# A change to a kernel

A Trainium2 kernel in raw Bass for eight cores. Each change is traced through the code before it is run; then its result is given, and at the end why.

## The inputs

From the reference program:

~~~python
D_MODEL = 1024
BATCH = 2
SEQ = 16384
DEPTH = 1
N_MEM = 256
D_FF = 2816
D_CONV = D_MODEL
CONV_WIDTH = 31
D_SGU = D_MODEL
SGU_GROUPS = 4
CHUNK = 128
X_HEADS = 4
X_HEAD_DIM = D_MODEL // X_HEADS
D_IN = 2 * D_CONV + 2 * D_SGU + 2 * D_MODEL
EPS_RMS = 1e-6
EPS_LN = 1e-5
def setup_inputs(seed: int = 0) -> dict:
    key = jax.random.key(seed)
    ks = jax.random.split(key, 32)
    def dense(k, shape, fan_in):
        return jax.random.normal(k, shape, jnp.float32) * (fan_in ** -0.5)
    def gain(k, shape):
        return 1.0 + 0.02 * jax.random.normal(k, shape, jnp.float32)
    def small(k, shape):
        return 0.02 * jax.random.normal(k, shape, jnp.float32)
    L = DEPTH
    return {
        "x": jax.random.normal(ks[0], (BATCH, SEQ, D_MODEL), jnp.float32),
        "mem": jax.random.normal(ks[1], (BATCH, N_MEM, D_MODEL), jnp.float32),
        "ffn1_norm": gain(ks[2], (L, D_MODEL)),
        "ffn1_w_gu": dense(ks[3], (L, D_MODEL, 2 * D_FF), D_MODEL),
        "ffn1_w_down": dense(ks[4], (L, D_FF, D_MODEL), D_FF),
        "mix_norm": gain(ks[5], (L, D_MODEL)),
        "w_in": dense(ks[6], (L, D_MODEL, D_IN), D_MODEL),
        "b_in": small(ks[7], (L, D_IN)),
        "conv_w": dense(ks[8], (L, CONV_WIDTH, D_CONV), CONV_WIDTH),
        "conv_b": small(ks[9], (L, D_CONV)),
        "conv_ln_g": gain(ks[10], (L, D_CONV)),
        "conv_ln_b": small(ks[11], (L, D_CONV)),
        "w_a_out": dense(ks[12], (L, D_CONV, D_MODEL), D_CONV),
        "sgu_ln_g": gain(ks[13], (L, D_SGU)),
        "sgu_ln_b": small(ks[14], (L, D_SGU)),
        "sgu_w": dense(ks[15], (L, SGU_GROUPS, CHUNK, CHUNK), CHUNK),
        "sgu_b": gain(ks[16], (L, SGU_GROUPS, CHUNK)),
        "w_b_out": dense(ks[17], (L, D_SGU, D_MODEL), D_SGU),
        "w_out": dense(ks[18], (L, D_MODEL, D_MODEL), D_MODEL),
        "xattn_norm": gain(ks[19], (L, D_MODEL)),
        "mem_norm": gain(ks[20], (L, D_MODEL)),
        "w_q": dense(ks[21], (L, D_MODEL, D_MODEL), D_MODEL),
        "w_kv": dense(ks[22], (L, D_MODEL, 2 * D_MODEL), D_MODEL),
        "w_o": dense(ks[23], (L, D_MODEL, D_MODEL), D_MODEL),
        "ffn2_norm": gain(ks[24], (L, D_MODEL)),
        "ffn2_w_gu": dense(ks[25], (L, D_MODEL, 2 * D_FF), D_MODEL),
        "ffn2_w_down": dense(ks[26], (L, D_FF, D_MODEL), D_FF),
        "final_norm": gain(ks[27], (D_MODEL,)),
    }
~~~

## The kernel

This version passes the check below. Parts that the changes do not touch are left out, as marked.

~~~python
import contextlib
import numpy as np
import concourse.bass as bass
import concourse.mybir as mybir
from concourse.bass_utils import run_bass_kernel_spmd
F32 = mybir.dt.float32
BF16 = mybir.dt.bfloat16
AF = mybir.ActivationFunctionType
ALU = mybir.AluOpType
AX = mybir.AxisListType
P = 128
D = 1024
DC = 8
DFF = 2816
FC = 22
TT = 512
NMEM = 256
HALO = 32
NCORES = 8
SEQ = 16384
SLOT_ELEMS = 4096
NSLOT = 7
EPS_RMS = 1e-6
EPS_LN = 1e-5
V_G_FFN1, V_G_MIX, V_G_XAT, V_G_MEM, V_G_FFN2, V_G_FIN = 0, 8, 16, 24, 32, 40
V_BIN = 48
V_CONVB, V_CLNG, V_CLNB = 96, 104, 112
V_SLNG = 120
V_SLNB = V_SLNG + 8
V_HMASK = V_SLNB + 8
NV = V_HMASK + 1
NBANK = 6
NSQ = 6
POOL_FROM = 2
NTF = 4
NST = 3
STW = TT + HALO
def gate_up(tag):
    return [("gu", "gu" + tag, jj) for jj in range(11)]
def down(tag):
    return [("down", "dn" + tag, c) for c in range(DC)]
class Count:
    def __init__(self):
        self.n = {}
    def up(self, name, by=1):
        self.n[name] = self.n.get(name, 0) + by
        return self.n[name]
    def at(self, name):
        return self.n.get(name, 0)
class Tables:
    def __init__(self, NT):
        self.plan, self.done_at = [], []
        self.bank, self.tf, self.sq, self.rs, self.conv = [], [], [], [], []
        self.padd = []
        self.n = Count()
        self.norm(("xn_rdy", self.n.up("xn_rdy", DC)))
        for i in range(4):
            self.stage([("cols", "wkv", i)], "kv_rdy", 4)
        self.each("wst_rdy", 1)
        self.each("b2_rdy", 1)
        for i in range(2):
            self.stage([("cols", "wq", i)], "mk_rdy", 8)
        self.halo_norm("xh1_rdy")
        self.norm(("xn1_rdy", self.n.up("xn1_rdy", DC)))
        self.norm(("xn_rdy", self.n.up("xn_rdy", DC)))
        for i in range(2):
            self.stage([("cols", "wo", i)], "mk_rdy", 8)
        self.begin = []
        for it in range(NT):
            self.begin.append(len(self.plan))
            if it == 0:
                self.ffn_pair()
            elif it > 1:
                self.ffn("1")
            if it != 1:
                self.norm(None, it >= POOL_FROM)
                here = len(self.rs) - 1
            if it == 0:
                self.halo_norm("xh2_rdy")
            self.glu(halo=it == 0)
            self.rs[here] = ("at_rdy", self.n.at("at_rdy"))
            self.mixer(it)
            self.norm(None)
            self.attention()
            self.norm(None, it >= POOL_FROM)
            here = len(self.rs) - 1
            if 0 < it < NT - 1:
                self.norm(("xn1_rdy", self.n.up("xn1_rdy", DC)), it >= POOL_FROM)
            self.ffn("2", raw=True)
            self.rs[here] = ("h_rdy", self.n.at("h_rdy"))
            if it == 0:
                self.norm(None)
                here = len(self.rs) - 1
            self.norm(("y_rdy", self.n.up("y_rdy", DC)), it >= POOL_FROM)
        self.begin += 2 * [len(self.plan)]
        self.loads = []
        loads = Count()
        for w in range(len(self.plan)):
            self.loads.append(loads.up((w % NSLOT, self.cast(w))))
    def cast(self, w):
        if self.plan[w][0] == "mem":
            return False
        return w < self.begin[1] or w < self.begin[2] and self.late(w)
    def late(self, w):
        return self.plan[w][1] not in ("gu1", "dn1") and self.plan[w][2] % 2 == 1
    def stored(self, w):
        return self.cast(w) and w >= self.begin[0] and (w >= self.begin[1] or not self.late(w))
    def each(self, name, count, by=1):
        self.bank += [(name, self.n.up(name, by)) for _ in range(count)]
    def take(self, names):
        self.plan += names
        self.done_at += [None for _ in names]
    def give(self, count):
        for _ in range(count):
            self.done_at[self.done_at.index(None)] = len(self.bank)
    def stage(self, names, rdy, count):
        self.take(names)
        self.each(rdy, count)
        self.give(len(names))
    def norm(self, last, by_pool=False):
        if by_pool:
            self.padd.append((len(self.sq), self.n.at("padd")))
        for c in range(DC - 1):
            if by_pool:
                self.sq.append(("padd", self.n.up("padd") if c else self.n.at("padd") + 1))
            else:
                self.sq.append(("sq_free", self.n.up("sq_free")))
        if by_pool:
            self.n.up("padd")
        self.sq.append(("ns_full", self.n.up("ns_full")))
        self.n.up("sq_full", DC)
        self.rs.append(last)
    def halo_norm(self, rdy):
        self.sq.append(("ns_full", self.n.up("ns_full")))
        self.n.up("sq_full")
        self.rs.append((rdy, self.n.up(rdy, DC)))
    def gate(self, rdy, raw):
        full = self.n.up("tf_full")
        self.bank.append(("graw", self.n.up("graw")) if raw else ("tf_full", full))
        self.bank.append((rdy, self.n.up(rdy)))
        self.tf.append(self.bank[-1])
    def ffn(self, tag, raw=False):
        for name in gate_up(tag):
            self.take([name])
            for _ in range(2):
                self.gate("hid_rdy", raw)
            self.give(1)
        for name in down(tag):
            self.stage([name], "h_rdy", 1)
    def ffn_pair(self):
        for name in gate_up("1"):
            self.take([name])
            for _ in range(2):
                self.gate("hid_rdy", False)
            self.each("hh_rdy", 1)
            for _ in range(2):
                self.gate("hid1_rdy", False)
            self.give(1)
        for name in down("1"):
            self.take([name])
            self.each("h_rdy", 1)
            self.each("hd_rdy", 1)
            self.each("h1_rdy", 1)
            self.give(1)
    def glu(self, halo):
        for p in range(2):
            self.take([("cols", "win", p), ("cols", "win", 2 + p)])
            for _ in range(4):
                self.gate("at_rdy", True)
            if halo:
                self.each("halo_rdy", 1)
            self.give(2)
    def mixer(self, it):
        for p in range(2):
            self.stage([("cols", "win", 6 + p)], "vb_rdy", 4)
        by_pool = it >= POOL_FROM
        if by_pool:
            base = self.n.at("padd")
            self.padd.append((len(self.sq), base))
            self.n.up("padd", 2 * DC - 2)
        for p in range(2):
            self.take([("cols", "cv", p), ("cols", "win", 4 + p)])
            for c in range(4 * p, 4 * p + 4):
                last = c == DC - 1
                if by_pool and not last:
                    self.sq += [("padd", base + 2 * max(c, 1) - 1), ("padd", base + 2 * max(c, 1))]
                else:
                    self.sq.append(("sq_free", self.n.up("sq_free")))
                    self.sq.append(("stat_full", it + 1) if last else ("sq_free", self.n.up("sq_free")))
                self.each("sq_full", 1, 2)
                self.conv.append(len(self.bank))
                self.each("u_rdy", 1)
            self.give(2)
        for p in range(2):
            self.take([("cols", "win", 10 + p)])
            for _ in range(4):
                self.each("gb_rdy", 1)
                self.each("sp_rdy", 1)
            self.give(1)
        for p in range(2):
            self.stage([("cols", "wb", p)], "t2_rdy", 4)
        for p in range(2):
            self.take([("cols", "win", 8 + p), ("cols", "wa", p)])
            for _ in range(4):
                self.gate("mg_rdy", raw=False)
            self.give(2)
        for p in range(2):
            self.stage([("cols", "wout", p)], "h_rdy", 4)
    def attention(self):
        self.take([("mem", "mk", 0), ("mem", "mk", 1), ("mem", "vw", 0), ("mem", "vw", 1)])
        self.each("e_rdy", 6, 2)
        self.each("pt_rdy", 1)
        self.each("e_rdy", 1, 2)
        self.each("pt_rdy", 1)
        self.each("e_rdy", 1, 2)
        self.give(2)
        self.each("ha_rdy", 6)
        self.each("pt_rdy", 2)
        self.each("ha_rdy", 2)
        for p in range(2):
            self.each("h_rdy", 4)
            self.give(1)
def build_program(NT):
    nc = bass.Bass("TRN2", target_bir_lowering=False)
    es = contextlib.ExitStack()
    def dram_in(name, shape, dt=F32):
        return nc.dram_tensor(name, list(shape), dt, kind="ExternalInput").ap()
# ... lines 228 to 247 left out
    y_d = nc.dram_tensor("y", [NT, P, DC, TT], F32, kind="ExternalOutput").ap()
    tables = Tables(NT)
    plan, done_at = tables.plan, tables.done_at
    sids = {}
    for desc in plan[tables.begin[0]:]:
        sids.setdefault(desc, len(sids))
    scratch = nc.dram_tensor("wscratch", [len(sids), P, SLOT_ELEMS], BF16, kind="Internal").ap()
    h1dram = nc.dram_tensor("h1scratch", [P, DC, TT], F32, kind="Internal").ap()
    adram = nc.dram_tensor("ascratch", [DC, P, HALO + TT], BF16, kind="Internal")
    def sb(name, shape, dt):
        return es.enter_context(nc.sbuf_tensor("sb_" + name, list(shape), dt))
    def sem(name):
        return es.enter_context(nc.semaphore(name))
# ... lines 261 to 294 left out
    psum = [es.enter_context(nc.psum_tensor("ps%d" % i, [P, TT], F32)) for i in range(8)]
# ... lines 296 to 311 left out
    KT = hid[:, 16:20, :].rearrange("p a (b n) -> p (a b) n", n=NMEM)
    VT = hid[:, 20:24, :].rearrange("p a (b n) -> p (a b) n", n=NMEM)
    vws = [vtok[:, :, :].rearrange("p a (b n) -> p (a b) n", n=TT), xg[:, :, :]]
    c_sem = {k: sem("c_" + k) for k in ("vecs", "gate", "bvb", "mem", "xh")}
    scr_sem = [sem("scr%d" % i) for i in range(len(sids))]
    cslot_sem = [sem("cslot%d" % i) for i in range(NSLOT)]
    wslot_sem = [sem("wslot%d" % i) for i in range(NSLOT)]
# ... lines 319 to 323 left out
    S = {k: sem(k) for k in (
# ... lines 325 to 331 left out
    def hid1(j):
        if j < 8:
            return vtok[:, :, :].rearrange("p a (b n) -> p (a b) n", n=TT)[:, j, :]
        if j < 16:
            return gv[:, 2:4, :].rearrange("p a b -> p (a b)").bitcast(BF16)[:, (j - 8) * TT:(j - 7) * TT]
        return aT[:, j - 16, HALO:HALO + TT]
    def vcol(c):
        return vecs[:, c:c + 1]
    def slot_cols(s):
        return slots_t[:, s, :].rearrange("p (kc n) -> p kc n", n=512)
    def slot_conv(s):
        return slots_t[:, s, :].rearrange("p (g s n) -> p g s n", g=16, s=8)
    def slot_down(s):
        return slots_t[:, s, 0:FC * P].rearrange("p (kc n) -> p kc n", n=P)
    def slot_len(desc):
        return FC * P if desc[0] == "down" else SLOT_ELEMS
    def slot_is_free(e, w):
        v = w - NSLOT
        if v >= 0:
            e.wait_ge(S["pe_grp"], done_at[v])
            if tables.stored(v):
                e.wait_ge(scr_sem[sids[plan[v]]], 16)
    def slot_is_full(e, w):
        e.wait_ge((cslot_sem if tables.cast(w) else wslot_sem)[w % NSLOT], 16 * tables.loads[w])
    def sp_program(e):
        e.dma_start(out=vecs[:, :], in_=vecs_d[:, :]).then_inc(c_sem["vecs"], 16)
        w_n = 0
        s_n = 0
        def load(w):
            s, desc = w % NSLOT, plan[w]
            sid, ne = sids[desc], slot_len(desc)
            slot_is_free(e, w)
            e.wait_ge(scr_sem[sid], 16)
            e.dma_start(out=slots_t[:, s, 0:ne], in_=scratch[sid, :, 0:ne]).then_inc(wslot_sem[s], 16)
        def stores(upto):
            nonlocal s_n
            while s_n < upto:
                if tables.stored(s_n):
                    sid, ne = sids[plan[s_n]], slot_len(plan[s_n])
                    slot_is_full(e, s_n)
                    e.dma_start(out=scratch[sid, :, 0:ne], in_=slots_t[:, s_n % NSLOT, 0:ne]).then_inc(scr_sem[sid], 16)
                s_n += 1
        def weights(upto):
            nonlocal w_n
            while w_n < min(upto, len(plan)):
                if not tables.cast(w_n):
                    load(w_n)
                w_n += 1
                stores(w_n if w_n <= tables.begin[1] else w_n - 3)
        def stacks(it, lo, hi):
            for c in range(lo, hi):
                n = it * DC + c
                s = n % NST
                if n >= NST:
                    e.wait_ge(S["pe_grp"], tables.conv[n - NST])
                e.wait_ge(a_sem[c], 16 * (it + 1))
                for j in range(4):
                    src = bass.AP(tensor=adram, offset=c * P * STW + 1 + j, ap=[[4 * STW, 32], [1, 4 * STW - 4]])
                    e.dma_start(out=stack[32 * j:32 * j + 32, s, :, :].rearrange("p g m -> p (g m)")[:, 0:4 * STW - 4],
                                in_=src).then_inc(st_sem[s], 16)
        e.dma_start(out=gv[:, 2:4, :].rearrange("p a b -> p (a b)"), in_=mem_d[:, :]).then_inc(c_sem["mem"], 16)
        e.dma_start(out=gate_s, in_=gate_d[:, :]).then_inc(c_sem["gate"], 16)
        e.dma_start(out=lnst[:, 0, 0:DC * HALO], in_=xh_d[:, :]).then_inc(c_sem["xh"], 16)
        for i in range(2):
            e.dma_start(out=hr[:, i, :, :], in_=x_d[i]).then_inc(x_sem[i], 16)
        e.dma_start(out=bvb[:, :], in_=bvb_d[:, :]).then_inc(c_sem["bvb"], 16)
        for i in range(2):
            e.wait_ge(S["mk_rdy"], 16)
            e.dma_start(out=scratch[sids["mem", "mk", i], :, :],
                        in_=hid[:, 8 * i:8 * i + 8, :]).then_inc(scr_sem[sids["mem", "mk", i]], 16)
        for i in range(2):
            e.wait_ge(S["mk_rdy"], 8 * i + 24)
            e.dma_start(out=scratch[sids["mem", "vw", i], :, :], in_=vws[i]).then_inc(scr_sem[sids["mem", "vw", i]], 16)
        m0 = tables.begin[0] + 19
        weights(m0 + 4)
        e.wait_ge(S["h1_rdy"], DC)
        e.dma_start(out=h1dram[:, :, :], in_=hr[:, 1, :, :]).then_inc(h1_sem, 16)
        stacks(0, 0, 3)
        weights(m0 + 7)
        stacks(0, 3, 8)
        weights(m0 + 20)
        e.wait_ge(S["cs_rdy"], DC)
        e.wait_ge(h1_sem, 16)
        e.dma_start(out=hr[:, 1, :, :], in_=h1dram[:, :, :]).then_inc(x_sem[1], 16)
        weights(tables.begin[1])
        for it in range(1, NT):
            at = tables.begin[it]
            if it > 1:
                weights(at + 6 + NSLOT)
                e.wait_ge(S["y_rdy"], DC * it)
                e.dma_start(out=y_d[it - 1], in_=hr[:, (it - 1) % 2, :, :]).then_inc(y_sem, 16)
            a0 = at + (19 if it > 1 else 0) + NSLOT
            weights(a0 + 2)
            stacks(it, 0, 3)
            if it == 1:
                e.wait_ge(S["y_rdy"], DC)
                e.dma_start(out=y_d[0], in_=hr[:, 0, :, :]).then_inc(y_sem, 16)
            weights(a0 + 6)
            stacks(it, 3, 8)
            weights(a0 + 14)
            if it + 1 < NT:
                i = (it + 1) % 2
                e.wait_ge(S["cs_rdy"], DC * (it + 1))
                e.dma_start(out=hr[:, i, :, :], in_=x_d[it + 1]).then_inc(x_sem[i], 16)
            weights(tables.begin[it + 1])
        e.wait_ge(S["y_rdy"], DC * NT)
        e.dma_start(out=y_d[NT - 1], in_=hr[:, (NT - 1) % 2, :, :]).then_inc(y_sem, 16)
        e.wait_ge(y_sem, 16 * NT)
    def pool_program(e):
        def casts(lo, hi):
            for w in range(lo, hi):
                if tables.cast(w):
                    slot_is_free(e, w)
                    kind, key, j = plan[w]
                    ne = slot_len(plan[w])
                    e.dma_start(out=slots_t[:, w % NSLOT, 0:ne], in_=w_d[key][j]).then_inc(cslot_sem[w % NSLOT], 16)
        n_n = 0
        def total():
            nonlocal n_n
            first, base = tables.padd[n_n]
            n_n += 1
            for c in range(1, DC):
                e.wait_ge(S["sq_full"], first + c + 1)
                if base + c > 1:
                    e.wait_ge(S["padd"], base + c - 1)
                i = (first + c) % NSQ
                e.tensor_tensor(out=sq[:, i, :] if c == DC - 1 else pacc[:, 0, :],
                                in0=sq[:, first % NSQ, :] if c == 1 else pacc[:, 0, :],
                                in1=sq[:, i, :], op=ALU.add).then_inc(S["padd"], 1)
        def totals():
            nonlocal n_n
            first, base = tables.padd[n_n]
            n_n += 1
            for c in range(1, DC):
                for q in range(2):
                    e.wait_ge(S["sq_full"], first + 2 * c + q + 1)
                    before = base + (2 * c - 3 + q if c > 1 else 0)
                    if before:
                        e.wait_ge(S["padd"], before)
                    i = (first + 2 * c + q) % NSQ
                    e.tensor_tensor(out=sq[:, i, :] if c == DC - 1 else pacc[:, q, :],
                                    in0=sq[:, (first + q) % NSQ, :] if c == 1 else pacc[:, q, :],
                                    in1=sq[:, i, :], op=ALU.add).then_inc(S["padd"], 1)
        def centred(it, o):
            n = DC * (it - POOL_FROM)
            e.wait_ge(S["lnv_rdy"], it + 1)
            for c in range(DC):
                e.tensor_tensor(out=hr[:, o, c, :], in0=hr[:, o, c, :], in1=lnst[:, 0, :],
                                op=ALU.subtract).then_inc(S["psub"], 1)
            e.wait_ge(S["lns_rdy"], it + 1)
            for c in range(DC):
                e.wait_ge(S["psub"], n + c + 1)
                e.tensor_tensor(out=hr[:, o, c, :], in0=hr[:, o, c, :], in1=lnrs[:, :], op=ALU.mult).then_inc(S["pmul"], 1)
        casts(0, tables.begin[1])
        for it in range(NT):
            if it >= POOL_FROM:
                total()
            for c in range(DC):
                e.wait_ge(a_sem[c], 16 * (it + 1))
                e.tensor_copy(aT[:, c, 0:HALO], aT[:, c, TT:TT + HALO]).then_inc(S["halo_cp"], 1)
            if it == 0:
                casts(tables.begin[1], tables.begin[2])
            if it >= POOL_FROM:
                totals()
                centred(it, (it + 1) % 2)
                total()
                if it + 1 < NT:
                    total()
                total()
    def pe_program(e):
        k = Count()
        w_n = 0
        g_n = 0
        def bank():
            if g_n >= NBANK:
                name, count = tables.bank[g_n - NBANK]
                e.wait_ge(S[name], count)
            return psum[g_n % NBANK]
        def closed(ins):
            nonlocal g_n
            ins.then_inc(S["pe_grp"], 1)
            g_n += 1
        def slot():
            nonlocal w_n
            slot_is_full(e, w_n)
            w_n += 1
            return (w_n - 1) % NSLOT
        def norm_sum(n=TT, by_token=False):
            m, c = divmod(k.up("norm_sum") - 1, DC)
            if c == 0 and m >= 2:
                e.wait_ge(S["ln_rdy"], m - 1)
            e.wait_ge(S["sq_full"], k.up("sq_full"))
            i = (k.at("sq_full") - 1) % NSQ
            ps = psum[6 + m % 2]
            if by_token:
                for tc in range(4):
                    ins = e.matmul(ps[:, tc:tc + 1], sq[:, i, tc * P:(tc + 1) * P], ones_bf[:, 0:1],
                                   start=c == 0 and tc == 0, stop=c == DC - 1, skip_group_check=True)
            else:
                ins = e.matmul(ps[:, 0:n], ones_bf[:, :], sq[:, i, 0:n], start=c == 0, stop=c == DC - 1)
            ins.then_inc(S["ns_full" if c == DC - 1 else "sq_free"], 1)
        def pool_sum():
            m = k.up("norm_sum", DC) // DC - 1
            e.wait_ge(S["ln_rdy"], m - 1)
            first, base = tables.padd[k.up("pool_sum") - 1]
            e.wait_ge(S["padd"], base + DC - 1)
            k.up("sq_full", DC)
            e.matmul(psum[6 + m % 2][:, :], ones_bf[:, :], sq[:, (first + DC - 1) % NSQ, :],
                     start=True, stop=True).then_inc(S["ns_full"], 1)
        def halo_sum():
            m = k.up("norm_sum", DC) // DC - 1
            if m >= 2:
                e.wait_ge(S["ln_rdy"], m - 1)
            e.wait_ge(S["sq_full"], k.up("sq_full"))
            i = (k.at("sq_full") - 1) % NSQ
            for c in range(DC):
                ins = e.matmul(psum[6 + m % 2][:, 0:HALO], ones_bf[:, :], sq[:, i, c * HALO:(c + 1) * HALO],
                               start=c == 0, stop=c == DC - 1)
            ins.then_inc(S["ns_full"], 1)
        def halo_groups(views, src):
            po = bank()
            for i, (wv, cc) in enumerate(views):
                for c in range(DC):
                    ins = e.matmul(po[:, i * HALO:(i + 1) * HALO], wv[:, c, cc * P:(cc + 1) * P], src[:, c, :],
                                   start=c == 0, stop=c == DC - 1)
            closed(ins)
        def proj(wv, cc, src, n=TT, wait_for=None):
            po = bank()
            for c in range(DC):
                if wait_for:
                    e.wait_ge(S[wait_for], k.up(wait_for))
                ins = e.matmul(po[:, 0:n], wv[:, c, cc * P:(cc + 1) * P], src[:, c, 0:n],
                               start=c == 0, stop=c == DC - 1)
            closed(ins)
        def proj2(wa, ca, wb, cb, src, wait_for, n=TT):
            nonlocal g_n
            pa = bank()
            g_n += 1
            pb = bank()
            g_n -= 1
            for c in range(DC):
                e.wait_ge(S[wait_for], k.up(wait_for))
                ia = e.matmul(pa[:, 0:n], wa[:, c, ca * P:(ca + 1) * P], src[:, c, 0:n], start=c == 0, stop=c == DC - 1)
                if c == DC - 1:
                    closed(ia)
                ib = e.matmul(pb[:, 0:n], wb[:, c, cb * P:(cb + 1) * P], src[:, c, 0:n], start=c == 0, stop=c == DC - 1)
            closed(ib)
        def ffn_up_pair():
            for jj in range(11):
                wv = slot_cols(slot())
                for sub in range(2):
                    if jj == 0 and sub == 0:
                        proj2(wv, 0, wv, 2, xn1, "xn1_rdy")
                    else:
                        proj(wv, sub, xn1)
                        proj(wv, 2 + sub, xn1)
                if jj == 0:
                    e.wait_ge(S["xh1_rdy"], DC)
                halo_groups([(wv, cc) for cc in range(4)], xh1)
                if jj == 0:
                    e.wait_ge(S["xn_rdy"], k.up("xn_rdy", DC))
                for sub in range(2):
                    proj(wv, sub, xn)
                    proj(wv, 2 + sub, xn)
        def ffn_down_pair():
            for c in range(DC):
                wv = slot_down(slot())
                po = bank()
                for j in range(FC):
                    if c == 0:
                        e.wait_ge(S["hid_rdy"], k.up("hid_rdy"))
                    ins = e.matmul(po[:, :], wv[:, j, :], hid[:, j, :], start=j == 0, stop=j == FC - 1)
                closed(ins)
                po = bank()
                e.wait_ge(S["hh_rdy"], 11)
                for j in range(FC):
                    ins = e.matmul(po[:, 0:HALO], wv[:, j, :], hidh[:, j, :], start=j == 0, stop=j == FC - 1)
                closed(ins)
                po = bank()
                e.wait_ge(S["hid1_rdy"], FC)
                for j in range(FC):
                    ins = e.matmul(po[:, :], wv[:, j, :], hid1(j), start=j == 0, stop=j == FC - 1)
                closed(ins)
                if c:
                    norm_sum()
        def ffn_up(src, ready, after):
            for jj in range(11):
                wv = slot_cols(slot())
                for sub in range(2):
                    if jj == 0 and sub == 0:
                        proj2(wv, 0, wv, 2, src, ready)
                    else:
                        proj(wv, sub, src)
                        proj(wv, 2 + sub, src)
                    after(2 * jj + sub)
        def ffn_down(sums):
            for c in range(DC):
                wv = slot_down(slot())
                po = bank()
                for j in range(FC):
                    if c == 0:
                        e.wait_ge(S["hid_rdy"], k.up("hid_rdy"))
                    ins = e.matmul(po[:, :], wv[:, j, :], hid[:, j, :], start=j == 0, stop=j == FC - 1)
                closed(ins)
                for _ in range(sums[c]):
                    norm_sum()
        def glu(it, halo):
            for p in range(2):
                wvv, wvg = slot_cols(slot()), slot_cols(slot())
                for cc in range(4):
                    if p == 0 and cc == 0:
                        proj2(wvg, 0, wvv, 0, xg, "xg_rdy")
                        if it >= POOL_FROM:
                            pool_sum()
                        else:
# ... lines 647 to 655 left out
        def conv(it, c, wc):
            n = it * DC + c
            pc = bank()
            e.wait_ge(st_sem[n % NST], 64 * (n // NST + 1))
            for s in range(8):
                for g in range(4):
                    ins = e.matmul(pc[32 * g:32 * g + 32, :], wc[:, g, s, :], stack[:, n % NST, g, 4 * s:4 * s + TT],
                                   start=s == 0, stop=s == 7)
            closed(ins)
        def conv_sums(c):
            for q in range(2):
                i = k.up("sq_full") - 1
                e.wait_ge(S["sq_full"], i + 1)
                ins = e.matmul(psum[6 + q][:, :], ones_bf[:, :], sq[:, i % NSQ, :], start=c == 0, stop=c == DC - 1)
                if q == 1 and c == DC - 1:
                    ins.then_inc(S["stat_full"], 1)
                else:
                    ins.then_inc(S["sq_free"], 1)
        def pool_stats():
            first, base = tables.padd[k.up("pool_sum") - 1]
            k.up("sq_full", 2 * DC)
            for q in range(2):
                e.wait_ge(S["padd"], base + 2 * DC - 3 + q)
                ins = e.matmul(psum[6 + q][:, :], ones_bf[:, :], sq[:, (first + 2 * DC - 2 + q) % NSQ, :], start=True, stop=True)
                ins.then_inc(S["stat_full" if q else "sq_free"], 1)
        def mixer(it):
            glu(it, halo=it == 0)
            for p in range(2):
                wv = slot_cols(slot())
                for tc in range(4):
                    pv = bank()
                    for c in range(DC):
                        if p == 0 and tc == 0:
                            e.wait_ge(S["xn_rdy"], k.up("xn_rdy"))
                        ins = e.matmul(pv[:, :], xn[:, c, tc * P:(tc + 1) * P], wv[:, c, :], start=c == 0, stop=c == DC - 1)
                    closed(ins)
            e.wait_ge(S["ln_rdy"], k.at("norm_sum") // DC)
            for p in range(2):
                wc, wv = slot_conv(slot()), slot_cols(slot())
                for cc in range(4):
                    c = 4 * p + cc
                    conv(it, c, wc[:, 4 * cc:4 * cc + 4, :, :])
                    proj(wv, cc, xn)
                    if c and it < POOL_FROM:
                        conv_sums(c - 1)
            if it < POOL_FROM:
                conv_sums(DC - 1)
            for p in range(2):
                wv = slot_cols(slot())
                for cc in range(4):
                    c = 4 * p + cc
                    proj(wv, cc, xn)
                    if c == 1 and it >= POOL_FROM:
                        pool_stats()
                    pm = bank()
                    for tc in range(4):
                        if c == 0:
                            e.wait_ge(S["vtok_rdy"], k.up("vtok_rdy"))
                        ins = e.matmul(pm[:, tc * P:(tc + 1) * P], vtok[:, tc, c * P:(c + 1) * P], WsT[:, c // 2, :],
                                       start=True, stop=True)
                    closed(ins)
            for p in range(2):
                wv = slot_cols(slot())
                if p == 0:
                    proj2(wv, 0, wv, 1, hid[:, 0:8, :], "sp_rdy")
                for cc in range(2 if p == 0 else 0, 4):
                    proj(wv, cc, hid[:, 0:8, :])
            for p in range(2):
                wvg, wva = slot_cols(slot()), slot_cols(slot())
                for cc in range(4):
                    proj(wvg, cc, xn)
                    proj(wva, cc, hid[:, 8:16, :], TT, "cs_rdy" if p == 0 and cc == 0 else None)
            e.wait_ge(S["lnv_rdy"], it + 1)
            for p in range(2):
                wv = slot_cols(slot())
                if p == 0:
                    proj2(wv, 0, wv, 1, hid[:, 16:24, :], "mg_rdy")
                for cc in range(2 if p == 0 else 0, 4):
                    proj(wv, cc, hid[:, 16:24, :])
                    if 4 * p + cc >= 2:
                        norm_sum(by_token=True)
# ... lines 737 to 740 left out
            pb = bank()
            g_n -= 1
            for c in range(DC):
                if tc == 0:
                    e.wait_ge(S["xg_rdy"], k.up("xg_rdy"))
                ia = e.matmul(pa[:, :], xg[:, c, tc * P:(tc + 1) * P], mk[0][:, c, :], start=c == 0, stop=c == DC - 1)
                if c == DC - 1:
                    closed(ia)
                ib = e.matmul(pb[:, :], xg[:, c, tc * P:(tc + 1) * P], mk[1][:, c, :], start=c == 0, stop=c == DC - 1)
            closed(ib)
        def scores_last(mk):
            nonlocal g_n
            pa = bank()
            for c in range(DC):
                ins = e.matmul(pa[:, :], xg[:, c, 3 * P:4 * P], mk[0][:, c, :], start=c == 0, stop=c == DC - 1)
            closed(ins)
            g_n += 1
            pb = bank()
            g_n -= 1
            for c in range(DC):
                if c == 4:
                    turn()
                ins = e.matmul(pb[:, :], xg[:, c, 3 * P:4 * P], mk[1][:, c, :], start=c == 0, stop=c == DC - 1)
            closed(ins)
        def turn():
            e.wait_ge(S["pn_rdy"], k.up("pn_rdy"))
            i = (k.at("pn_rdy") - 1) % 2
            pb = bank()[:, :].bitcast(BF16)
            for m in range(DC):
                ins = e.transpose(pb[:, m * P:(m + 1) * P], pn[:, i, m * P:(m + 1) * P], identb[:, :])
            closed(ins)
        def values(it, vw, half):
            e.wait_ge(S["pt_rdy"], k.up("pt_rdy", 2))
            for c in range(DC):
                if half == 0 and c == 6:
                    turn()
                    turn()
                po = bank()
                for m in range(DC):
                    ins = e.matmul(po[:, 0:256], vw[c // 4][:, m, (c % 4) * P:(c % 4 + 1) * P],
                                   pt[:, m, half * 256:(half + 1) * 256], start=m == 0, stop=m == DC - 1)
                closed(ins)
                if half and c >= 4 and it < POOL_FROM:
                    norm_sum()
        def attention(it):
            mk = [slot_cols(slot()), slot_cols(slot())]
            scores(mk, 0)
            norm_sum(by_token=True)
            norm_sum(by_token=True)
            scores(mk, 1)
            scores(mk, 2)
            turn()
            scores_last(mk)
            vw = [slot_cols(slot()), slot_cols(slot())]
            values(it, vw, 0)
            values(it, vw, 1)
        for c in range(DC):
            norm_sum(NMEM)
        for p in range(4):
            wv = slot_cols(slot())
            for cc in range(4):
                proj(wv, cc, xn, NMEM, "xn_rdy" if p == 0 and cc == 0 else None)
        e.wait_ge(S["sguw_rdy"], 1)
        ps = bank()
        for g in range(4):
            ins = e.transpose(ps[:, g * P:(g + 1) * P], sguw_s[:, g, :], ident)
        closed(ins)
        e.wait_ge(S["wst_rdy"], 1)
        ps = bank()
        for g in range(4):
            ins = e.matmul(ps[:, g * P:(g + 1) * P], ones_bf[:, :], WsT[:, g, :], start=True, stop=True)
        closed(ins)
        for p in range(2):
            wv = slot_cols(slot())
            if p == 0:
                e.wait_ge(S["kv_rdy"], 16)
            for cc in range(4):
                for hp in range(2):
                    ps = bank()
                    for h in range(2):
                        for dc in range(2):
                            kc = 4 * hp + 2 * h + dc
                            ins = e.matmul(ps[:, h * NMEM:(h + 1) * NMEM], wv[:, kc, cc * P:(cc + 1) * P], KT[:, kc, :],
                                           start=dc == 0, stop=dc == 1)
                    closed(ins)
        halo_sum()
        for c in range(DC):
            norm_sum()
        for p in range(2):
            wv = slot_cols(slot())
            if p:
                for c in range(DC):
                    norm_sum()
            for m in range(DC):
                ps = bank()
                for dc in range(2):
                    kc = 2 * (m // 2) + dc
                    ins = e.matmul(ps[:, :], VT[:, kc, (m % 2) * P:(m % 2 + 1) * P], wv[:, kc, :], start=dc == 0, stop=dc == 1)
                closed(ins)
        for it in range(NT):
            def after1(j):
                if j == 0 and it:
                    if it > POOL_FROM:
                        pool_sum()
                    else:
                        norm_sum()
            def after2(j):
                if it < POOL_FROM:
                    if j == 0:
                        for c in range(4):
                            norm_sum()
                    if 3 <= j <= 10 and it:
                        norm_sum()
                elif j == 1 or j == 11 and it + 1 < NT:
                    pool_sum()
            if it == 0:
                ffn_up_pair()
                ffn_down_pair()
            elif it > 1:
                ffn_up(xn1, "xn1_rdy", after1)
                ffn_down(8 * [0])
            mixer(it)
            attention(it)
            ffn_up(xg, "xg_rdy", after2)
            if it == 0:
                ffn_down([0, 3, 3, 2, 2, 2, 2, 1])
            else:
                ffn_down([0, 1, 1, 1, 1, 1, 1, 1] if it < POOL_FROM else 8 * [0])
        pool_sum()
    def act_program(e):
        k = Count()
        g_n = 0
        def full(g):
            e.wait_ge(S["pe_grp"], g + 1)
            return psum[g % NBANK]
        def tf_take():
            use = k.up("tf_full") - 1
            if use >= NTF:
                name, count = tables.tf[use - NTF]
                e.wait_ge(S[name], count)
            return use % NTF
        def sq_take():
            use = k.up("sq_full") - 1
            if use >= NSQ:
                name, count = tables.sq[use - NSQ]
                e.wait_ge(S[name], count)
            return use % NSQ
        def square(hc, n=TT):
            i = sq_take()
            e.activation(sq[:, i, 0:n], hc, AF.Square).then_inc(S["sq_full"], 1)
        def chunk_raw(h, gcol, c):
            e.wait_ge(S["h_rdy"], k.up("h_rdy"))
            e.activation(xg[:, c, :], h[:, c, :], AF.Copy, scale=vcol(gcol + c)).then_inc(S["xg_rdy"], 1)
            square(h[:, c, :])
        def rms(n=TT, by_token=False):
            m = k.up("rstd_rdy") - 1
            e.wait_ge(S["ns_full"], m + 1)
            ps = psum[6 + m % 2]
            if m >= 3 and tables.rs[m - 3]:
                name, count = tables.rs[m - 3]
                e.wait_ge(S[name], count)
            if by_token:
                e.activation(rtok[:, 0:4], ps[:, 0:4], AF.Ln, bias=cst[:, 0:1], scale=1.0 / D).then_inc(S["ln_rdy"], 1)
                e.wait_ge(S["ln_rdy"], m + 1)
                e.activation(rtok[:, 4:8], rtok[:, 0:4], AF.Exp, bias=cst[:, 2:3], scale=-0.5).then_inc(S["rstd_rdy"], 1)
            else:
                if m:
                    e.wait_ge(S["rstd_rdy"], m)
                if k.at("lns"):
                    e.wait_ge(S["lns_rdy"], k.at("lns"))
                e.activation(lnms[:, 0:n], ps[:, 0:n], AF.Ln, bias=cst[:, 0:1], scale=1.0 / D).then_inc(S["ln_rdy"], 1)
                e.wait_ge(S["ln_rdy"], m + 1)
                e.activation(rr[:, m % 3, 0:n], lnms[:, 0:n], AF.Exp, scale=-0.5).then_inc(S["rstd_rdy"], 1)
        def gate(g, n, func, **kw):
            t = tf_take()
            ps = full(g)
            e.activation(tmpf[:, t, 0:n], ps[:, 0:n], func, **kw).then_inc(S["tf_full"], 1)
        def gate_raw(func, **kw):
            t = (k.up("tf_full") - 1) % NTF
            e.wait_ge(S["graw"], k.up("graw"))
            e.activation(tmpf[:, t, :], tmpf[:, t, :], func, **kw).then_inc(S["tf_full"], 1)
        def ffn1(it):
            nonlocal g_n
            for j in range(FC):
                gate(g_n, TT, AF.Silu)
                g_n += 2
                if j == 1 and it:
                    rms()
                if j % 2 and it == 0:
                    i = j // 2
                    if i >= 2:
                        e.wait_ge(S["hh_rdy"], i - 1)
                    ps = full(g_n)
                    e.activation(th[:, i % 2, 0:2 * HALO], ps[:, 0:2 * HALO], AF.Silu).then_inc(S["hs_rdy"], 1)
                    g_n += 1
                    for _ in range(2):
                        gate(g_n, TT, AF.Silu)
                        g_n += 2
        def a_store(it, c):
            e.wait_ge(S["at_rdy"], DC * it + c + 1)
            e.dma_start(out=adram.ap()[c], in_=aT[:, c, :]).then_inc(a_sem[c], 16)
        def glu_first():
            nonlocal g_n
            for p in range(2):
                for cc in range(4):
                    gate_raw(AF.Sigmoid, bias=vcol(V_BIN + 8 + 4 * p + cc))
                    g_n += 2
                    if p:
                        e.wait_ge(S["halo_rdy"], 1)
                        a_store(0, cc)
                if p == 0:
                    e.wait_ge(S["hh_rdy"], 11)
                ps = full(g_n)
                for cc in range(4):
                    e.activation(th[:, p, cc * HALO:(cc + 1) * HALO], ps[:, cc * HALO:(cc + 1) * HALO], AF.Sigmoid,
                                 bias=vcol(V_BIN + 8 + 4 * p + cc)).then_inc(S["hg_rdy"], 1)
                g_n += 1
            e.wait_ge(S["halo_rdy"], 2)
            for c in range(4, DC):
                a_store(0, c)
        def mixer(it, o):
            nonlocal g_n
            if it == 0:
                glu_first()
            else:
                for c in range(DC):
                    gate_raw(AF.Sigmoid, bias=vcol(V_BIN + 8 + c))
                    g_n += 2
                    if c:
                        a_store(it, c - 1)
                a_store(it, DC - 1)
            for p in range(2):
                for tc in range(4):
                    e.wait_ge(S["vb_rdy"], k.up("vb_rdy"))
                    vh = gv[:, tc, p * 512:(p + 1) * 512]
                    e.activation(vh, vh, AF.Gelu_apprx_tanh).then_inc(S["gv_rdy"], 1)
                    g_n += 1
            if it:
                e.wait_ge(y_sem, 16 * it)
            else:
                e.wait_ge(h1_sem, 16)
# ... lines 982 to 1009 left out
            for c in range(DC):
                if it >= POOL_FROM:
                    e.wait_ge(S["pmul"], k.up("pmul"))
                else:
# ... lines 1014 to 1021 left out
        def exps(tc, g, g2):
            e.wait_ge(S["nb_rdy"], k.up("nb_rdy"))
            if tc >= 2:
                e.wait_ge(S["pn_rdy"], k.at("pn0") + tc - 1)
            ps = [full(g), full(g2)]
            for h in range(4):
                e.activation(ex[:, tc % 2, h * NMEM:(h + 1) * NMEM], ps[h // 2][:, (h % 2) * NMEM:(h % 2 + 1) * NMEM],
                             AF.Exp, bias=snb[:, tc, h:h + 1], scale=rtok[:, 4 + tc:5 + tc],
                             accum_out=ssm[:, tc, h:h + 1]).then_inc(S["e_rdy"], 1)
        def turned(tc, g):
            ps = full(g)[:, :].bitcast(BF16).rearrange("p (m n) -> p m n", m=DC)
            e.activation(pt[:, :, tc * P:(tc + 1) * P], ps, AF.Copy).then_inc(S["pt_rdy"], 1)
        def attention():
            nonlocal g_n
            exps(0, g_n, g_n + 1)
            exps(1, g_n + 2, g_n + 3)
            turned(0, g_n + 6)
            exps(2, g_n + 4, g_n + 5)
            turned(1, g_n + 8)
            exps(3, g_n + 7, g_n + 9)
            turned(2, g_n + 16)
            turned(3, g_n + 17)
            g_n += 28
            k.up("pn0", 4)
        def ffn2(nxt):
            nonlocal g_n
            for j in range(FC):
                gate_raw(AF.Silu)
                g_n += 2
                if nxt is not None and 2 <= j <= 9:
                    square(nxt[:, j - 2, :])
                if nxt is not None and j == 12:
                    rms()
        def halo_square():
            i = sq_take()
            e.activation(sq[:, i, 0:DC * HALO].rearrange("p (c n) -> p c n", n=HALO), xhr, AF.Square).then_inc(S["sq_full"], 1)
# ... lines 1058 to 1081 left out
        for it in range(NT):
# ... lines 1083 to 1124 left out
    def dve_program(e):
        k = Count()
        g_n = 0
        def full(g):
            e.wait_ge(S["pe_grp"], g + 1)
            return psum[g % NBANK]
        def own(ins):
            ins.then_inc(S["dve_own"], 1)
            e.wait_ge(S["dve_own"], k.up("dve_own"))
        def tf_next():
            use = k.up("tf_full")
            e.wait_ge(S["tf_full"], use)
            return (use - 1) % NTF
        def td_next():
            return (k.up("td") - 1) % 2
        def norm():
            m = k.up("rstd_rdy")
            e.wait_ge(S["rstd_rdy"], m)
            return (m - 1) % 3
        def normalised(h, gcol, i, c, dst, rdy, n=TT):
            e.scalar_tensor_tensor(out=dst[:, c, 0:n], in0=h[:, c, :], scalar=vcol(gcol + c),
                                   in1=rr[:, i, 0:n], op0=ALU.mult, op1=ALU.mult).then_inc(S[rdy], 1)
        def gate_raw(i):
            t = k.at("tf_full") % NTF
            ps = full(g_n)
            e.tensor_tensor(out=tmpf[:, t, :], in0=ps[:, :], in1=rr[:, i, :], op=ALU.mult).then_inc(S["graw"], 1)
        def times_gate(dst, g, n=TT, rdy="hid_rdy"):
            t = tf_next()
            ps = full(g)
            e.tensor_tensor(out=dst, in0=ps[:, 0:n], in1=tmpf[:, t, 0:n], op=ALU.mult).then_inc(S[rdy], 1)
# ... lines 1155 to 1190 left out
        def residual(hc, n, rdy):
            nonlocal g_n
            ps = full(g_n)
            e.tensor_tensor(out=hc, in0=ps[:, 0:n], in1=hc, op=ALU.add).then_inc(S[rdy], 1)
            g_n += 1
        def mixer(h, it, o):
# ... lines 1197 to 1255 left out
            for c in range(DC):
# ... lines 1257 to 1264 left out
                e.tensor_tensor(out=hid[:, c, :], in0=tmpd[:, d, :], in1=hid[:, c, :], op=ALU.mult).then_inc(S["sp_rdy"], 1)
                if it < POOL_FROM:
                    own(e.tensor_tensor(out=hr[:, o, c, :], in0=hr[:, o, c, :], in1=lnst[:, 0, :], op=ALU.subtract))
                g_n += 2
            if it < POOL_FROM:
                e.wait_ge(S["lns_rdy"], it + 1)
            for c in range(DC):
                for cn in range(2 * c, min(2 * c + 2, DC) if it < POOL_FROM else 0):
                    e.tensor_tensor(out=hr[:, o, cn, :], in0=hr[:, o, cn, :], in1=lnrs[:, :],
                                    op=ALU.mult).then_inc(S["accn_rdy"], 1)
# ... lines 1275 to 1289 left out
        def largest(tc, g, g2):
            for q in range(2):
                ps = full(g2 if q else g)
                ins = e.tensor_reduce(smx[:, tc, 2 * q:2 * q + 2], ps[:, :].rearrange("p (h m) -> p h m", h=2), AX.X, ALU.max)
            own(ins)
            if tc == 0:
                norm()
            e.tensor_scalar(snb[:, tc, :], smx[:, tc, :], rtok[:, 4 + tc:5 + tc], -1.0, ALU.mult, ALU.mult).then_inc(S["nb_rdy"], 1)
        def softmax(tc):
            e.wait_ge(S["e_rdy"], k.up("e_rdy", 4))
            if k.at("pn_rdy") >= 2:
                e.wait_ge(S["pe_grp"], turns[k.at("pn_rdy") - 2])
            own(e.reciprocal(src_[:, tc, :], ssm[:, tc, :]))
            e.tensor_tensor(out=pn[:, k.at("pn_rdy") % 2, :].rearrange("p (h m) -> p h m", h=4),
                            in0=ex[:, tc % 2, :].rearrange("p (h m) -> p h m", h=4),
                            in1=src_[:, tc, :].unsqueeze(2).broadcast_to([P, 4, NMEM]), op=ALU.mult).then_inc(S["pn_rdy"], 1)
            k.up("pn_rdy")
        turns = []
        def attention(h):
            nonlocal g_n
            turns.extend(g_n + g + 1 for g in (6, 8, 16, 17))
            largest(0, g_n, g_n + 1)
            largest(1, g_n + 2, g_n + 3)
            softmax(0)
            largest(2, g_n + 4, g_n + 5)
            softmax(1)
            largest(3, g_n + 7, g_n + 9)
            softmax(2)
            softmax(3)
            g_n += 10
            for c in range(DC):
                if c == 6:
                    g_n += 2
                residual(h[:, c, 0:256], 256, "ha_rdy")
            for c in range(DC):
                residual(h[:, c, 256:512], 256, "h_rdy")
        def ffn2(h, nxt):
            nonlocal g_n
            i = norm()
            for j in range(FC):
                gate_raw(i)
                times_gate(hid[:, j, :], g_n + 1)
                g_n += 2
                if nxt is not None and j == 13:
                    i1 = norm()
                if nxt is not None and 14 <= j <= 21:
                    normalised(nxt, V_G_FFN1, i1, j - 14, xn1, "xn1_rdy")
            for c in range(DC):
# ... lines 1338 to 1388 left out
        for it in range(NT):
# ... lines 1390 to 1401 left out
        def _(e):
            sp_program(e)
        @block.tensor
        def _(e):
            pe_program(e)
        @block.scalar
        def _(e):
            act_program(e)
        @block.vector
        def _(e):
            dve_program(e)
        @block.gpsimd
        def _(e):
            pool_program(e)
# ... lines 1416 to 1421 left out
    def fm(v):
        return f(v).reshape(-1, P).T
    def cols(w):
        return f(f(w).reshape(DC, P, -1, 512).transpose(2, 1, 0, 3).reshape(-1, P, SLOT_ELEMS))
    def gate_up(w):
        return f(f(w).reshape(DC, P, 2, 11, 256).transpose(3, 1, 0, 2, 4).reshape(11, P, SLOT_ELEMS))
    def down(w):
        return f(f(w).reshape(FC, P, DC, P).transpose(2, 1, 0, 3).reshape(DC, P, FC * P))
    def features(t):
        return f(t.T.reshape(DC, P, -1).transpose(1, 0, 2))
# ... lines 1432 to 1479 left out
_PROG_CACHE = {}
def _run(inputs, NT=8, trace=False):
    key = NT
    if key not in _PROG_CACHE:
        _PROG_CACHE[key] = build_program(NT)
    nc = _PROG_CACHE[key]
# ... lines 1486 to 1494 left out
def kernel(**inputs):
    out, _ = _run(inputs, NT=SEQ // 4 // TT)
    return out
~~~

## The check

Each version is built for the chip and then run in the instruction-level simulator with its race detector on. The run must end, and the outputs must be finite and agree with the reference within bounds. A version can fail by a data race, a semaphore race, a deadlock, NaN or inf, wrong values, a read of memory that it has not written, or a refusal by the build. The simulator fills memory that was never written with NaN and refuses most reads of bytes that still belong to an earlier tile. The race detector takes semaphore waits and drains, with what follows from them, as order. Queue order serves between TensorE's matmuls and transposes, except in the row-tile case below; on another engine it does not order a compute instruction's write after an earlier compute instruction's read, whatever the distance. It also counts as data races, when nothing orders them, two engines on one PSUM bank and 32-partition quadrant, reads included; two matmuls from different row tiles of one tiling mode into one bank and quadrant; and two Pool instructions in which different Q7 cores both read or both write the same 16 partitions, the cores being counted from each operand's start partition. A wait on an engine's compute instruction covers its earlier compute instructions. Most reads of SBUF or PSUM bytes last written under another tensor's name are refused, padding included.

## Change 1, to the kernel above

~~~diff
--- before.py
+++ after.py
@@ -31,7 +31,7 @@
 NV = V_HMASK + 1
 NBANK = 6
 NSQ = 6
-POOL_FROM = 2
+POOL_FROM = 3
 NTF = 4
 NST = 3
 STW = TT + HALO
@@ -92,7 +92,7 @@
                 self.norm(None)
                 here = len(self.rs) - 1
             self.norm(("y_rdy", self.n.up("y_rdy", DC)), it >= POOL_FROM)
-        self.begin += 2 * [len(self.plan)]
+        self.begin += 3 * [len(self.plan)]
         self.loads = []
         loads = Count()
         for w in range(len(self.plan)):
@@ -100,11 +100,11 @@
     def cast(self, w):
         if self.plan[w][0] == "mem":
             return False
-        return w < self.begin[1] or w < self.begin[2] and self.late(w)
+        return w < self.begin[1] or w < self.begin[3] and self.late(w)
     def late(self, w):
         return self.plan[w][1] not in ("gu1", "dn1") and self.plan[w][2] % 2 == 1
     def stored(self, w):
-        return self.cast(w) and w >= self.begin[0] and (w >= self.begin[1] or not self.late(w))
+        return self.cast(w) and w >= self.begin[0] and (w >= self.begin[2] or not self.late(w))
     def each(self, name, count, by=1):
         self.bank += [(name, self.n.up(name, by)) for _ in range(count)]
     def take(self, names):
@@ -489,8 +489,8 @@
             for c in range(DC):
                 e.wait_ge(a_sem[c], 16 * (it + 1))
                 e.tensor_copy(aT[:, c, 0:HALO], aT[:, c, TT:TT + HALO]).then_inc(S["halo_cp"], 1)
-            if it == 0:
-                casts(tables.begin[1], tables.begin[2])
+            if it < 2:
+                casts(tables.begin[it + 1], tables.begin[it + 2])
             if it >= POOL_FROM:
                 totals()
                 centred(it, (it + 1) % 2)
@@ -858,7 +858,7 @@
                 ffn_down_pair()
             elif it > 1:
                 ffn_up(xn1, "xn1_rdy", after1)
-                ffn_down(8 * [0])
+                ffn_down([0, 1, 1, 1, 1, 1, 1, 1] if it < POOL_FROM else 8 * [0])
             mixer(it)
             attention(it)
             ffn_up(xg, "xg_rdy", after2)
~~~

### Trace

1. The diff, hunk by hunk.
- `POOL_FROM = 3`: tile 2 leaves the Pool path. This touches `sq`, `pacc`, `padd`, `psub`, `pmul`, PSUM banks 6 and 7, and every `it >= POOL_FROM` test.
- `self.begin += 3 * [...]`: one more sentinel entry.
- `cast`: odd weights of tiles 1 and 2 are cast by Pool DMA. This touches `cslot_sem`, `wslot_sem` and `loads`.
- `stored`: odd weights go to `scratch` from tile 2, not tile 1. This touches `scr_sem` and the SP stores.
- Pool: `casts(begin[it + 1], begin[it + 2])` for tiles 0 and 1.
- PE: in tile 2 `ffn_down` gets seven `norm_sum` calls.

2. Sizes. `_run(inputs, NT=SEQ // 4 // TT)` gives NT = 8. `begin` holds eight starts and three sentinels; `begin[3]` is the start of tile 3, and Pool reads at most `begin[1 + 2]`. No index overruns.

3. Is each scratch row written once, and before its first load? In tile 0 a non-late weight has `cast` true and `not late`, so it is stored. All of `gu1` and `dn1` count as non-late. Late weights of tile 0 and tile 1 satisfy neither clause of `stored`. Late weights of tile 2 satisfy `w >= begin[2]` and are stored once. The `mem` entries return False from `cast` and are stored separately by SP. A late weight is first loaded in tile 3, where `load` has `e.wait_ge(scr_sem[sid], 16)`. In tiles 1 and 2 the late entries are casts, so `load` skips them. Each `scr_sem` reaches 16 exactly once.

4. Can a slot be overwritten while SP still stores it? `slot_is_free` waits for `done_at[v]` and, if `stored(v)`, for `scr_sem`. Tile 1's odd slots are no longer read by SP, so the PE wait alone is enough there. In tile 2 the store's own `slot_is_full` waits for `16 * loads[w]`, and the next load of that slot waits for the store. `loads` counts per `(slot, cast)` with the new `cast`, and the increments on one `cslot_sem` are separated by a PE use. No second increment can satisfy an older wait.

5. Does the SP/Pool/PE chain deadlock in tile 2? Offsets from `begin[2]`: gu1 0–10, dn1 11–18, win0 19, win2 20, win1 21, win3 22, win6 23, win7 24, cv0 25, win4 26, cv1 27, win5 28, win10 29, win11 30, wb 31–32, win8 33, wa0 34, win9 35, wa1 36, wout 37–38, mem 39–42, gu2 43–53, dn2 54–61.
- First trips: `weights(at + 13)` loads only ffn1 entries, with no late store among them. Then `y_rdy >= 16` and the y store of tile 1.
- `weights(a0 + 2)` is `at + 28`. Its stores reach offset 24, so win1, win3 and win7 must be cast. Those casts need offsets 14, 15 and 17 done, which are dn1 groups already loaded. The load of 26 needs win0 done.
- Cast 28 needs the store of 21, issued once `w_n` is 25. Load 29 needs the store of 22, issued at `w_n` 26.

6. Middle and last trips. `weights(a0 + 6)` is `at + 32`: load 31 needs win7 done and stored, and that store came at `w_n` 28. The stores of cv1 and win5 need casts whose predecessors 20 and 21 end with the glu. `stacks(2, 3, 8)` needs convolutions 0 to 4, whose weights 25 to 28 are present by then. `weights(a0 + 14)` is `at + 40`: the stores reach 36, whose cast needs 29. Load 43 then needs the store of 36, already issued. The last late entry is 61, cast after 54 is done and stored when `w_n` passes 64 in tile 3; the load at 68 waits on it after it is issued. No cycle appears.

7. Does Pool, parked in tile 2's casts, hold something back? The halo copies of tile 1 precede those casts, so tile 2's glu has its halo. Pool has no `total`, `totals` or `centred` for tile 2. The copies of tile 2 come after the last cast and are wanted by tile 3's aT. They wait for `a_sem[c] >= 48`, so the a_store has finished reading the bytes the copy overwrites.

8. Do PE sums balance in tile 2? The y norm of tile 1 gets seven sums in ffn2's `ffn_down`, and its eighth at `after1(0)`, where `2 > 3` is false. The mix norm gets seven in the changed `ffn_down`; the eighth belongs in `glu`, in the `else` partly left out. Tile 0 uses the same split: `ffn_down_pair` gives seven. Tile 1 also arrives there one short, since `[0, 3, 3, 2, 2, 2, 2, 1]` totals 15 of 16. A `norm_sum` there for each non-Pool tile is consistent with both.

9. PSUM 6 and 7 in tile 2. Mix sums start with a wait on `ln_rdy` for the norm two earlier, and the intervening y norm is read out at ACT's `j == 1` in ffn1. `conv_sums` is preceded by `e.wait_ge(S["ln_rdy"], k.at("norm_sum") // DC)`, and the by-token sums by `lnv_rdy`. The PSUM page of the Trainium skill says engines meeting in one bank and quadrant collide; these waits separate them. Within TensorE, issue order serves.

10. `sq` ring. Tile 2's tables emit `sq_free` entries (`ns_full` or `stat_full` for the last of each) for the mix norm, the 16 LN operands, the attention norm, the ffn2 norm, xn1 and y. PE matches: `conv_sums`, the by-token sums (six in `mixer`, two in `attention`), four sums in `values`, four at `after2(0)`, eight at j = 3 to 10, and seven plus `after1(0)` of tile 3, where `3 > 3` is false. ACT's square for j = 2 precedes PE's sum at j = 3, so nothing circular arises.

11. Transition at tile 3. The first `padd` base is 0, and `centred` has `n = DC * (it - POOL_FROM)` = 0. Pool's order total, totals, total, total, total matches the tables; tile 7 drops one through `it + 1 < NT` and `0 < it < NT - 1`. DVE's `it < POOL_FROM` branches cover tile 2 with `own` on the subtraction and `lns_rdy >= 3` before the product. ACT's matching wait, and parts of the DVE mixer, are left out and cannot be checked.

12. Values and legality. The same weights reach the slots, by cast rather than by a scratch copy, and the casting DMAs stay on the Pool queue; the DMA page of the Trainium skill requires SWDGE for a cast. No new operand or buffer appears.

13. Weighing. No fault was found in the printed lines. The riskiest new access is a tile-2 slot overwrite after a late store, closed by `if tables.stored(v): e.wait_ge(scr_sem[sids[plan[v]]], 16)`. The residual risk is a left-out line tied to tile 2 rather than `POOL_FROM`. The version is expected to pass.

Verdict before the run: it passes the check (chance of passing: 85 in 100).

### Result

The version passed the check. It also gave the right result on a Trainium2 chip.

## Why change 1 passed

A near version deadlocked:

~~~text
DeadlockException: Deadlock detected!
simulate(): machine quiescent with 5 timeline(s) still parked — deadlock:
  Core 0: PE waits for ACT, ACT waits for PE.
  Core 0: PE is stuck at I-8793 (EventSemaphore, just before kernel.py:574): xg_rdy (Sem201) is 55 and must be >= 56. ACT I-25085 (Activation, kernel.py:893) would add 1, but comes 3 instructions after I-25082, where ACT is stuck; 136 more instructions would add to it.
  Core 0: ACT is stuck at I-25082 (EventSemaphore, just before kernel.py:890): sq_free (Sem199) is 114 and must be >= 115. PE I-8798 (Matmult, kernel.py:531) would add 1, but comes 5 instructions after I-8793, where PE is stuck; 83 more instructions would add to it.
[cut]
~~~

From that version to this one:

~~~diff
--- before.py
+++ after.py
@@ -859,5 +859,5 @@
             elif it > 1:
                 ffn_up(xn1, "xn1_rdy", after1)
-                ffn_down(8 * [0])
+                ffn_down([0, 1, 1, 1, 1, 1, 1, 1] if it < POOL_FROM else 8 * [0])
             mixer(it)
             attention(it)
~~~

The easiest break is tile 2's mix norm. With `POOL_FROM = 3` its squares must be summed by the PE, yet the `it > 1` path previously ran `ffn_down(8 * [0])`, which sums nothing. ACT's `chunk_raw` alternates an `xg` write with a square. `NSQ = 6` slots hold six squares, and the seventh, in `sq_take`, needs the first slot released by `sq_free`.

The changed line, `ffn_down([0, 1, 1, 1, 1, 1, 1, 1] if it < POOL_FROM else 8 * [0])`, issues seven sums before `mixer`. One is left for `glu`, after `proj2(wvg, 0, wvv, 0, xg, "xg_rdy")`.

The near version lacks only that line. The tables give 114 `sq_free` counts before tile 2's mix norm, so `sq_free` 115 frees its first square. Two full tiles give 48 `xg_rdy`, so 56 is its eighth chunk. ACT wrote seven chunks (55) and stuck at the seventh square. The PE stuck in `proj2` waiting for the eighth chunk; its first sum, I-8798, stands five instructions later. Each engine waits on work queued behind the other's wait. That rule comes from the code's ring and program order, and the message names both waits.

The kernel before the change was safe with `8 * [0]`, because Pool's `total()` released tile 2's squares through `padd`.

The trace in hindsight. The forecast was right. Step 8 decided it: it found the seven sums in the changed `ffn_down` and one left for `glu`. It checked only the count, however. Step 10 closed circularity for the xn1 squares alone, so the six-slot ring against `proj2` in tile 2's mix norm went untested, and step 13 named a slot overwrite as the riskiest access.

Step 8 rested on the left-out `else` in `glu`; the near version's I-8798, a `norm_sum` matmul five instructions after the `xg_rdy` wait, fits that reading. Step 11 left ACT's matching wait and parts of the DVE mixer open; the pass settles both for the simulator, and the chip run gave the right result. Steps 5 and 6 recount correctly.

To carry over. When a change moves a tile's reductions from one engine back to another, check that enough sums are issued before the consumer's wait for the producer's last chunk to keep the square ring moving, as well as that their total matches.
